# A change to a kernel

A Trainium2 kernel in raw Bass. Each change is traced through the code before it is run; then its result is given, and at the end why.

## The inputs

From the reference program:

~~~python
D_MODEL = 1024
BATCH = 1
SEQ = 256
DEPTH = 2
CHUNK = 64
N_MIXERS = 3
ROPE_THETA = 500000.0
EPS = 1e-6
NEG = -1e30
SWA_HEADS = 16
SWA_KV_HEADS = 2
SWA_HEAD_DIM = 64
SWA_WINDOW = 128
SWA_WINDOW_CHUNKS = SWA_WINDOW // CHUNK
SWA_ROT_DIM = SWA_HEAD_DIM // 4
SWA_QKV_DIM = (SWA_HEADS + 2 * SWA_KV_HEADS) * SWA_HEAD_DIM
SSM_D_INNER = 2 * D_MODEL
SSM_HEAD_DIM = 64
SSM_HEADS = SSM_D_INNER // SSM_HEAD_DIM
SSM_GROUPS = 8
SSM_STATE = 128
SSM_CONV = 4
SSM_BLOCK = CHUNK
SSM_CONV_DIM = SSM_D_INNER + 2 * SSM_GROUPS * SSM_STATE
SSM_IN_DIM = SSM_D_INNER + SSM_CONV_DIM + SSM_HEADS
MLA_HEADS = 16
MLA_Q_RANK = 768
MLA_KV_RANK = 256
MLA_NOPE_DIM = 64
MLA_ROPE_DIM = 32
MLA_V_DIM = 64
MLA_Q_BLOCK = 128
MLA_DOWN_DIM = MLA_Q_RANK + MLA_KV_RANK + MLA_ROPE_DIM
D_FF = 3584
N_EXPERTS = 8
TOP_K = 2
kernel_name = 'hybrid_swa_ssd_mla_moe_trunk'
~~~

The reference program's inputs, by name, type and shape:

~~~text
x: float32 [1, 256, 1024]
positions: int32 [1, 256]
ln_mix: float32 [2, 1024]
ln_ffn: float32 [2, 1024]
ln_final: float32 [1024]
swa_w_qkv: float32 [1, 1024, 1280]
swa_b_qkv: float32 [1, 1280]
swa_sinks: float32 [1, 16]
swa_w_o: float32 [1, 1024, 1024]
ssm_w_in: float32 [1, 1024, 6176]
ssm_conv_w: float32 [1, 4, 4096]
ssm_conv_b: float32 [1, 4096]
ssm_dt_bias: float32 [1, 32]
ssm_a_log: float32 [1, 32]
ssm_d: float32 [1, 32]
ssm_norm: float32 [1, 2048]
ssm_w_out: float32 [1, 2048, 1024]
mla_w_down: float32 [0, 1024, 1056]
mla_q_norm: float32 [0, 768]
mla_kv_norm: float32 [0, 256]
mla_w_uq: float32 [0, 768, 1536]
mla_w_ukv: float32 [0, 256, 2048]
mla_w_o: float32 [0, 1024, 1024]
ffn_w_gu: float32 [1, 1024, 7168]
ffn_w_down: float32 [1, 3584, 1024]
moe_w_router: float32 [1, 1024, 8]
moe_w_gu: float32 [1, 8, 1024, 7168]
moe_w_down: float32 [1, 8, 3584, 1024]
~~~

## The kernel

This version passes the check below. Parts that the changes do not touch are left out, as marked.

~~~python
import math
from contextlib import ExitStack
import numpy as np
import concourse.bass as bass
from concourse import mybir
ALU = mybir.AluOpType
ACT = mybir.ActivationFunctionType
F32 = mybir.dt.float32
F32R = mybir.dt.float32r
I32 = mybir.dt.int32
BF16 = mybir.dt.bfloat16
AXX = mybir.AxisListType.X
AXXY = mybir.AxisListType.XY
P = 128
T = 256
TT = T // P
D = 1024
KD = D // P
EPS = 1e-6
CH = 64
HEADS, KV, HD = 16, 2, 64
# ... lines 22 to 34 left out
CONV = 4
CT = (DI + 2 * G * N) // P
E = 8
RING = 6
SPLIT = 3
FAR = 4096.0
SLOT = 2048
QUAD = 32
CAP = 96
SMALL = 64
ROUNDS = -(-T // SMALL)
RANK_AT = (7, 0, 4, 1, 5, 2, 3, 6)
LARGE = 4
GROUPS = tuple(CAP // QUAD if r < LARGE else SMALL // QUAD for r in RANK_AT)
ROUND_ROWS = E * CAP
BLOCKS = 4
SETS = ((0, 512), (4 * 512, 384))
# ... lines 52 to 58 stand in the diff
    ctx = ExitStack()
    def sb(name, shape, dt=F32):
        align = ALIGN if math.prod(shape[1:]) >= ALIGN // 4 else 32
        return ctx.enter_context(nc.sbuf_tensor(name, shape, dt, align_bytes=align))
    def sem(name):
        return ctx.enter_context(nc.semaphore(name))
    with ctx:
# ... lines 66 to 94 left out
        def phase(**shapes):
            with ExitStack() as held:
                return [held.enter_context(nc.sbuf_tensor(name, [P, *s[0]], s[1], align_bytes=ALIGN))[:]
                        for name, s in shapes.items()]
# ... lines 99 to 102 left out
        decay_mov, decay_stat, after, ident_r = phase(
            decay_mov=((TT, REP, P), F32R), decay_stat=((2, 3, P), F32R), after=((P,), F32R), ident_r=((P,), F32R))
        hT, hT_hi, hT_lo = (sb(name, [P, KD, T], dt)[:] for name, dt in (("hT", F32), ("hT_hi", F32R), ("hT_lo", F32R)))
        slot_loaded = [sem(f"slot_loaded{r}") for r in range(RING)]
        hi_ready = sem("hi_ready")
        lo_ready = sem("lo_ready")
        chunk_used = sem("chunk_used")
        def loads_until(n):
            return sum(16 * len(stream[m]) for m in range(n % RING, n + 1, RING))
        e_loaded = [(slot_loaded[SLOT_OF[r]], loads_until(MOE0 - RING + SLOT_OF[r])) if SLOT_OF[r] < RING else
                    (sem(f"e_loaded{r}"), 0) for r in range(ERING)]
# ... lines 114 to 116 left out
        xs = sb("xs", [P, TT, D])
        ident = sb("ident", [P, P])
        tri = sb("tri", [P, P])
        tri_lt = sb("tri_lt", [P, P])
        ones = sb("ones", [P, P])
        jlt = sb("jlt", [P, E, E])
        invf = sb("invf", [P, NF])
        vT = sb("vT", [P, P])
# ... lines 125 to 132 left out
        pos_i = sb("pos_i", [P, TT], I32)
        st = sb("st", [P, 5, 8])
        trig = sb("trig", [P, 4, TT, 2 * NF])
        column = trig[:].rearrange("p a t f -> p (a t f)")
        sm = sb("sm", [P, TT, 4, HEADS])
        dts = sb("dts", [P, 12, 2 * SH])
# ... lines 139 to 159 stand in the diff
            oT_hi=((PAIRS, T), F32R), bias_q1=((512,), F32), mask_pair=((2 * CH,), BF16))
        oT_lo, = phase(oT_lo=((PAIRS, T), F32R))
# ... lines 162 to 172 left out
        _, _, e_last = phase(
            under_z=((G, TT, 256), F32), under_yT=((KI, T), F32), e_last=((SLOT,), F32))
        z, _, acc, Xdt, arg, yg_T, sq_acc, XC_last, U = phase(
            z=((G, TT, 256), F32), under_yT_lo=((KI, T), F32), acc=((4, T), F32),
            Xdt=((TT, REP * 64), F32), arg=((3, REP, P), F32), yg_T=((2, T), F32),
            sq_acc=((2, T), F32), XC_last=((4, T), F32), U=((4, T + 3), F32))
        XC = [xs[:, 0].rearrange("p (a b) -> p a b", b=T), xs[:, 1].rearrange("p (a b) -> p a b", b=T), XC_last]
# ... lines 180 to 204 stand in the diff
        def inv_of(q):
            return st[:, q, 6:8]
# ... lines 207 to 212 left out
        def rows_of(p):
            return GROUPS[p % E] * QUAD
# ... lines 215 to 227 left out
        x0_loaded, x1_loaded, ident_ready, gains0_loaded, gains0_T = map(
            sem, ("x0_loaded", "x1_loaded", "ident_ready", "gains0_loaded", "gains0_T"))
        gains0_sb, inv_ready = sem("gains0_sb"), sem("inv_ready")
        pos_loaded, vec_loaded, bc_loaded, bias_loaded, dtw_loaded = map(
            sem, ("pos_loaded", "vec_loaded", "bc_loaded", "bias_loaded", "dtw_loaded"))
        const_ready, vec_T, vec_sb = map(sem, ("const_ready", "vec_T", "vec_sb"))
        sq_done, var_done, sqrt_done, xs_done, xT_mm, hT_done, h_done = map(
            sem, ("sq_done", "var_done", "sqrt_done", "xs_done", "xT_mm", "hT_done", "h_done"))
        angle_done, trig_done, qkv_mm, qkv_sb, rope_done, qkT_mm, qkT_sb, s_mm, sm_sub, sm_exp = map(
            sem, ("angle_done", "trig_done", "qkv_mm", "qkv_sb", "rope_done", "qkT_mm", "qkT_sb", "s_mm",
                  "sm_sub", "sm_exp"))
        p_ready, pT_mm, pT_sb, o_mm, o_sb, wo_mm = map(
            sem, ("p_ready", "pT_mm", "pT_sb", "o_mm", "o_sb", "wo_mm"))
        fd_first, hn_done, hn_hi, hn_lo, inv_mm = map(sem, ("fd_first", "hn_done", "hn_hi", "hn_lo", "inv_mm"))
        f_gate, f_up, f_silu, f_h, f_T, f_Tsb = map(
            sem, ("f_gate", "f_up", "f_silu", "f_h", "f_T", "f_Tsb"))
        c_dt, c_nabs, c_e, c_u1, c_ln, c_ea, c_dtA, c_acol, c_z, c_zs = map(
            sem, ("c_dt", "c_nabs", "c_e", "c_u1", "c_ln", "c_ea", "c_dtA", "c_acol", "c_z", "c_zs"))
        c_dt_parts, c_dt_sb = sem("c_dt_parts"), sem("c_dt_sb")
        c_sums, c_sumsT, c_parts, c_stat, c_abx, c_exp0 = map(
            sem, ("c_sums", "c_sumsT", "c_parts", "c_stat", "c_abx", "c_exp0"))
        c_proj, c_u, c_pad, c_conv, c_xc, c_xT, c_cb, c_abc, c_xd, c_exp, c_m, c_y, c_yadd = map(
            sem, ("c_proj", "c_u", "c_pad", "c_conv", "c_xc", "c_xT", "c_cb", "c_abc", "c_xd",
# ... lines 251 to 267 stand in the diff
        block = ctx.enter_context(nc.Block())
        @block.sync
        def _(sp):
# ... lines 271 to 292 left out
            def expert_loads(at, e, a, b):
                for c in range(a, b):
                    sp.wait_ge(chunk_used, at * LAYER_CHUNKS + (MOE0 + c - ERING + 1))
# ... lines 296 to 309 left out
            sp.wait_ge(r_order, 1)
            rounds = sp.value_load(rounds_i[0:1, 0:1], min_val=1, max_val=ROUNDS)
            last = sp.snap(rounds * E - 1, min_val=E - 1, max_val=ROUNDS * E - 1)
            with sp.Fori(0, last) as it:
                here = sp.value_load(order_i[0:1, bass.ds(it % E, 1)], min_val=0, max_val=E - 1)
                expert_loads(it, here, ERING, LAYER_CHUNKS)
                following = sp.value_load(order_i[0:1, bass.ds(it % E + 1, 1)], min_val=0, max_val=E - 1)
# ... lines 317 to 319 left out
            for t in range(TT):
                sp.wait_ge(out_ready, t + 1)
                sp.dma_start(out[0, t * P:(t + 1) * P], xs[:, t]).then_inc(out_stored, 16)
            sp.wait_ge(out_stored, 16 * TT)
        @block.gpsimd
        def _(pool_e):
            pool_e.memset(ident[:], 0.0)
# ... lines 327 to 333 stand in the diff
            pool_e.memset(tri_lt[:], 1.0)
            pool_e.memset(ones[:], 1.0)
            pool_e.memset(jlt[:], 1.0)
            for i in range(NF):
                pool_e.memset(invf[:, i:i + 1], float(np.float32(THETA ** (-2.0 * i / ROT))))
# ... lines 339 to 349 left out
                pool_e.dma_start(dst, swa_b_qkv[0, a:a + dst.shape[-1]].partition_broadcast(P)).then_inc(bias_loaded, 16)
            for dst, src in ((sinks_in, swa_sinks), (dtb, ssm_dt_bias), (alog, ssm_a_log), (dsk, ssm_d)):
# ... lines 352 to 362 stand in the diff
            pool_e.drain()
            pool_e.memset(key_bias[:, 0:1], -FAR)
# ... lines 365 to 379 stand in the diff
                pool_e.wait_ge(c_yTsb, 2 * g + 2)
                pool_e.tensor_tensor(yg_T, yg_T, yg_T, ALU.mult)
# ... lines 382 to 394 stand in the diff
                act.dma_start(h[:, t], x[0, t * P:(t + 1) * P]).then_inc(loaded, 16)
            for a, src in ((0, ln_ffn), (16, ssm_norm), (32, ssm_conv_b)):
                rows = src.rearrange("l (k p) -> (l k) p", p=P)
                act.dma_start(vecs[a:a + rows.shape[0], :], rows).then_inc(vec_loaded, 16)
# ... lines 399 to 410 left out
            def ahead(n):
                while split[0] <= min(n, MOE0 - 1):
# ... lines 413 to 417 left out
                    act.activation(w_hi[:, m % SPLIT, 0:w], ring[:, m % RING, 0:w], ACT.Copy).then_inc(hi_ready, 1)
                    split[0] += 1
            def square(q, t):
                act.activation(xs[:, t, :], h[:, t, :], ACT.Square, accum_out=st[:, q, t:t + 1]).then_inc(sq_done, 1)
# ... lines 422 to 424 left out
            def norm_hi(q, pieces=range(4)):
                for i in pieces:
                    act.wait_ge(hT_done, 4 * q + i + 1)
                    part = (slice(None), slice((i % 2) * 4, (i % 2) * 4 + 4), slice((i // 2) * P, (i // 2 + 1) * P))
                    act.activation(hT_hi[part], hT[part], ACT.Copy).then_inc(hT_his, 1)
# ... lines 430 to 447 left out
            def heads_T(part):
                if part == 0:
                    act.wait_ge(qkT_mm, 1)
                    act.activation(kT.rearrange("p a (t n) -> p t a n", t=TT),
                                   bank[0][:].rearrange("p (t a n) -> p t a n", t=TT, a=KV), ACT.Copy).then_inc(qkT_sb, 1)
                for t in range(TT):
                    act.wait_ge(qkT_mm, 2 + 2 * part + t)
                    act.activation(qT[:, 4 * part:4 * part + 4, t * P:(t + 1) * P],
                                   bank[6 + t][:].rearrange("p (a b) -> p a b", b=P), ACT.Copy).then_inc(qkT_sb, 1)
            def exponentials(part, t):
                act.wait_ge(sm_sub, 2 * part + t + 1)
                act.activation(of_part(t, 2, part), of_part(t, 2, part), ACT.Exp)
                for p in range(2):
                    for i in range(4):
                        s = p * PAIRS + 4 * part + i
                        ins = act.activation(prob[:, t, s], bank[S_BANKS[part, t][p]][:, i * P:(i + 1) * P], ACT.Exp,
                                             scale=HD ** -0.5, bias=sm[:, t, 1, s:s + 1],
                                             accum_out=sm[:, t, 3, s:s + 1])
                ins.then_inc(sm_exp, 1)
            def weights_T(part, t):
                if part == 1:
                    act.wait_ge(o_mm, t + 1)
                for p in range(2):
                    act.wait_ge(pT_mm, 4 * part + 2 * t + p + 1)
                    s = p * PAIRS + 4 * t
                    act.activation(pT[:, s:s + 4, :], bank[S_BANKS[part, t][p]][:].rearrange("p (a b) -> p a b", b=P),
                                   ACT.Copy).then_inc(pT_sb, 1)
            def heads_out(part, t):
                act.wait_ge(o_mm, 2 * part + t + 1)
                act.activation(oT_hi[:, 4 * part:4 * part + 4, t * P:(t + 1) * P],
                               bank[O_BANK[part, t]][:].rearrange("p (a b) -> p a b", b=P), ACT.Copy).then_inc(o_sb, 1)
# ... lines 479 to 507 left out
            for j in range(NJ + 1):
# ... lines 509 to 517 left out
                if j >= 1:
                    for b in range(TT):
                        act.wait_ge(f_T, 2 * (j - 1) + b + 1)
                        act.activation(f_hT_hi[:, 4 * (j - 1):4 * j, b * P:(b + 1) * P],
                                       bank[4 + b][:].rearrange("p (a b) -> p a b", b=P),
                                       ACT.Copy).then_inc(f_This, 1)
# ... lines 524 to 542 left out
            for n in range(4):
                for t in range(TT):
                    i = 2 * n + t
                    ahead(Z0 + 2 * n + 3)
                    if n == 3:
                        act.wait_ge(hn_done, t + 1)
                        act.wait_ge(chunk_used, Z0 + 7 + t)
                        act.activation(hT_hi[:, 4 * t:4 * t + 4], hT[:, 4 * t:4 * t + 4], ACT.Copy).then_inc(hn_hi, 1)
                    act.wait_ge(*((c_z, n + 1), (chunk_used, Z0 + 2 * n + 2))[t])
                    act.activation(z[:, 2 * n:2 * n + 2, t], bank[i % 4][:].rearrange("p (g c) -> p g c", g=2),
                                   ACT.Silu, scale=inv_of(2)[:, t:t + 1]).then_inc(c_zs, 1)
            ahead(GR0 + 3)
            act.wait_ge(c_pad, 1)
            def decay_exponentials(g):
# ... lines 557 to 561 left out
                if g + 1 < G:
                    act.activation(decay_stat[:, (g + 1) % 2], decay_of, ACT.Copy,
                                   scale=of_group[:, g + 1:g + 2]).then_inc(c_stat, 1)
            for s in range(G + 2):
# ... lines 566 to 568 left out
                if s < G:
                    for i in range(2):
# ... lines 571 to 573 left out
                        for a in (2 * i, 2 * i + 1):
                            act.activation(acc[:, a], bank[i][:, (a % 2) * T:(a % 2 + 1) * T], ACT.Copy,
                                           scale=cwT[:, CONV - 1, tiles[a]:tiles[a] + 1])
                        if s >= 1:
                            act.wait_ge(c_conv, s)
                        act.activation(U[:, 2 * i:2 * i + 2, 3:], bank[i][:].rearrange("p (a b) -> p a b", b=T),
                                       ACT.Copy).then_inc(c_u, 1)
                    if s == 0:
                        act.wait_ge(c_parts, 1)
                        act.activation(decay_stat[:, 0], decay_of, ACT.Copy, scale=of_group[:, 0:1]).then_inc(c_stat, 1)
# ... lines 584 to 592 left out
                    for i, ct in enumerate(tiles):
                        act.activation(XC[s % 3][:, i], acc[:, i], ACT.Silu,
                                       bias=vT[:, 48 + ct:49 + ct]).then_inc(c_xc, 1)
# ... lines 596 to 601 left out
                if g >= 0:
                    act.wait_ge(c_gated, g + 1)
                    for k in range(2):
                        act.activation(yT_hi[:, 2 * g + k], yg_T[:, k], ACT.Copy,
                                       scale=vT[:, 32 + 2 * g + k:33 + 2 * g + k]).then_inc(c_yThi, 1)
# ... lines 607 to 613 left out
            act.dma_start(gain_row, ln_ffn[1].partition_broadcast(P)).then_inc(ffn_gain_loaded, 16)
# ... lines 615 to 619 left out
            for i in range(4):
                act.wait_ge(xT_mm, 12 + i + 1)
                part = (slice(None), slice((i % 2) * 4, (i % 2) * 4 + 4), slice((i // 2) * P, (i // 2 + 1) * P))
                act.activation(hT[part], bank[4 + i][:].rearrange("p (a b) -> p a b", b=P), ACT.Copy).then_inc(raw_T, 1)
            act.wait_ge(r_mm, 4)
            act.activation(logits_T, bank[0][0:96 + E, 0:T], ACT.Copy).then_inc(r_sb, 1)
            square(3, 1)
            act.wait_ge(var_done, 4)
            act.activation(st[:, 3, 4:6], st[:, 3, 2:4], ACT.Sqrt).then_inc(sqrt_done, 1)
            act.activation(root_table[:, 5:6], ones[:, 5:6], ACT.Exp)
            act.wait_ge(r_max, 1)
# ... lines 631 to 637 stand in the diff
            act.activation(root_table[:, 6:7], ones[:, 6:7], ACT.Silu)
            act.wait_ge(rows_ready, TT)
            act.dma_start(gain_row, ln_final.partition_broadcast(P)).then_inc(gain_loaded, 16)
            act.wait_ge(r_rounds, 1)
            rounds = act.value_load(rounds_i[0:1, 0:1], min_val=1, max_val=ROUNDS)
            def expert(it, p):
# ... lines 644 to 650 left out
                def hidden_T(s, banks):
                    act.wait_ge(m_T, it * (2 * E) + (2 * p + s + 1))
                    n = SETS[s][1] // P
                    for b in range(GROUPS[p]):
                        ins = act.activation(m_hTs[s][:, :, b], bank[banks[b]][:, 0:n * P].rearrange("p (a n) -> p a n", a=n),
                                             ACT.Copy)
# ... lines 657 to 674 stand in the diff
                        act.wait_ge(m_y, it * m_y_before(E) + (m_y_before(p) + b + 1))
                    else:
                        act.wait_ge(chunk_used, it * (E * LAYER_CHUNKS) + (MOE0 + (p + 1) * LAYER_CHUNKS))
                    if b == 0 and p > 0:
                        act.wait_ge(back_mm, it * (2 * TT * E) + 2 * TT * p)
                    for q in (2, 3):
                        quad, _, d, at = at_quad(p, 4 * b + q)
                        act.activation(yg[at, d * 256:(d + 1) * 256], bank[DOWN[b]][quad, 0:256], ACT.Copy
                                       ).then_inc(y_act, 1)
            with act.Fori(0, rounds) as it:
                for p in range(E):
                    expert(it, p)
                act.wait_ge(back_mm, it * (2 * TT * E) + 2 * TT * E)
            for n in range(2):
                for t in range(TT):
                    act.wait_ge(h_added, rounds * (2 * TT * E) + (2 * n + t + 1))
                    act.activation(xs[:, t, 512 * n:512 * (n + 1)], h[:, t, 512 * n:512 * (n + 1)], ACT.Square,
                                   accum_out=rt[:, 12, 2 * n + t:2 * n + t + 1]).then_inc(sq_final, 1)
# ... lines 693 to 695 left out
        def _(pe):
# ... lines 697 to 711 left out
            pe.transpose(bank[0][:, 0:16], gains0[0:16, :], ident[0:16, 0:16]).then_inc(gains0_T, 1)
# ... lines 713 to 750 left out
            pe.transpose(bank[7][:, P:2 * P], cwr[:], ident[:]).then_inc(vec_T, 1)
# ... lines 752 to 1075 left out
            ins.then_inc(r_logit, 1)
            turn(2, 8)
            pe.wait_ge(r_sel, 1)
            chosen = rt[:, 5].rearrange("p (t e) -> p t e", t=TT)
            pe.matmul(place[:, 0], tri_lt[:], chosen[:, 0, :], start=True, stop=True)
            pe.matmul(place[:, 1], ones[:], chosen[:, 0, :], start=True, stop=False)
            pe.matmul(place[:, 1], tri_lt[:], chosen[:, 1, :], start=False, stop=True).then_inc(r_cnt, 1)
            pe.matmul(counts, ones[:], chosen[:, 0, :], start=True, stop=False)
            pe.matmul(counts, ones[:], chosen[:, 1, :], start=False, stop=True).then_inc(r_cnt, 1)
            turn(2, 6)
# ... lines 1086 to 1095 stand in the diff
                groups = GROUPS[p]
                def have_e(c):
# ... lines 1098 to 1110 stand in the diff
                            quad = slice(q * QUAD, (q + 1) * QUAD)
                            ins = pe.matmul(bank[DOWN[n]][quad, 0:512], shares_T[0:rows_of(p - 1), t, quad],
# ... lines 1113 to 1123 stand in the diff
                        for a in range(SETS[s][1] // P):
                            ins = pe.transpose(bank[banks[b]][:, a * P:(a + 1) * P], m_hh[:, b, a * P:(a + 1) * P], ident[:])
                    ins.then_inc(m_T, 1)
                def up_or_gate(c, s, banks):
                    w, k = SETS[s][1], c % 8
                    have_e(c)
                    for b in range(groups):
                        for q in range(4):
                            quad, _, block_n, rows = at_quad(p, 4 * b + q)
# ... lines 1133 to 1136 left out
                def down(chunks):
                    for c in chunks:
                        have_e(32 + c)
                    for b in range(groups):
                        if chunks[0] == 0 and b == 2:
                            pe.wait_ge(m_h, it * (2 * E) + (2 * p + 2))
                        for c in chunks:
                            k0, k_n = down_tiles(c)
                            for k in range(k0, k0 + k_n):
                                hT_at, block_k, a = hidden_tile(k)
                                for q in range(4):
                                    quad, _, d, rows = at_quad(p, 4 * b + q)
                                    i = block_k * groups * QUAD + rows.start
                                    ins = pe.matmul(bank[DOWN[b]][quad, 0:256],
                                                    hT_at[:, a, i // P, i % P:i % P + QUAD],
                                                    e_slot(32 + c)[:, (k - k0) * D + d * 256:(k - k0) * D + (d + 1) * 256],
                                                    start=(k == 0), stop=(k == KF - 1), tile_position=(0, q * QUAD))
                            if b == groups - 1:
                                ins.then_inc(chunk_used, 1)
                        if chunks[-1] == 15 and b < groups - 1:
                            ins.then_inc(m_y, 1)
# ... lines 1158 to 1168 stand in the diff
                        pe.wait_ge(h_added, it * (2 * TT * E) + (2 * TT * p + k - 4))
                    up_or_gate(k, 0, GATE)
                    if p > 0 and k in (4, 6):
                        rows_back(k // 2 - 2)
                for k in range(KD):
                    up_or_gate(8 + k, 0, UP)
# ... lines 1175 to 1180 left out
                for k in range(KD):
                    up_or_gate(24 + k, 1, UP)
                if p > 0:
                    pe.wait_ge(h_added, it * (2 * TT * E) + (2 * TT * p + 2 * TT))
# ... lines 1185 to 1193 stand in the diff
                for chunks in down_groups(p):
                    down(chunks)
            with pe.Fori(0, rounds) as it:
                for p in range(E):
                    expert(it, p)
                pe.wait_ge(xg_sb, it * (2 * E) + (2 * E + 2))
                pe.wait_ge(shares_ready, it * E + E)
                for n in range(2):
                    pe.wait_ge(y_dve, it * y_before(E) + (6 + y_before(E - 1) + 2 * n + 2))
                    pe.wait_ge(y_act, it * y_before(E) + (6 + y_before(E - 1) + 2 * n + 2))
                    for t in range(TT):
                        pe.matmul(bank[2 * n + t][:], shares_T[0:rows_of(E - 1), t], yg[0:rows_of(E - 1), 512 * n:512 * (n + 1)],
                                  start=True, stop=True).then_inc(back_mm, 1)
                pe.wait_ge(h_added, it * (2 * TT * E) + (2 * TT * E + 2 * TT))
        @block.vector
        def _(dve):
# ... lines 1210 to 1230 left out
            def norm(q, gain_at):
                dve.wait_ge(sq_done, 2 * q + 2)
                i = root(q, D, st[:, q], var_done, sqrt_done, 1, q + 1)
                for t in range(TT):
                    dve.tensor_scalar(xs[:, t, :], h[:, t, :], i[:, t:t + 1], None, ALU.mult).then_inc(xs_done, 1)
# ... lines 1236 to 1261 left out
            def raw_gain(q, i, gain_at):
                dve.wait_ge(xT_mm, 4 * q + i + 1)
                k = gain_at + 4 * (i % 2)
                dve.tensor_tensor(hT[piece(i)], bank[4 + i][:].rearrange("p (a b) -> p a b", b=P),
                                  vT[:, k:k + 4].unsqueeze(2).to_broadcast([P, 4, P]), ALU.mult).then_inc(hT_done, 1)
            dve.wait_ge(gains0_T, 1)
            dve.tensor_copy(vT[:, 0:16], bank[0][:, 0:16]).then_inc(gains0_sb, 1)
# ... lines 1269 to 1290 left out
            inv = inverse(st[:, 0], sqrt_done, 1)
# ... lines 1292 to 1352 left out
            scale = HD ** -0.5
# ... lines 1354 to 1375 left out
            def out_lo(part, t):
                dve.wait_ge(o_sb, 2 * part + t + 1)
                at = (slice(None), slice(4 * part, 4 * part + 4), slice(t * P, (t + 1) * P))
# ... lines 1379 to 1478 left out
            dve.tensor_copy(dt_parts, bank[6][:, 0:T]).then_inc(c_dt_sb, 1)
# ... lines 1480 to 1516 left out
            for half in range(2):
                dve.tensor_tensor(hT[:, 4 * half:4 * half + 4], hT[:, 4 * half:4 * half + 4],
                                  bank[5][:, 0:T].unsqueeze(1).to_broadcast([P, 4, T]), ALU.mult).then_inc(hn_done, 1)
# ... lines 1520 to 1532 left out
            def decay_parts():
# ... lines 1534 to 1542 left out
                dve.tensor_scalar(left, left, lower, None, ALU.mult)
                dve.drain()
                dve.scalar_tensor_tensor(left, rounded, upper, left, ALU.mult, ALU.add)
# ... lines 1546 to 1552 stand in the diff
                dve.tensor_tensor(decay_mov, arg[:, 2, 0:TT].unsqueeze(2).to_broadcast([P, TT, REP, P]),
                                  of_head.unsqueeze(1).unsqueeze(3).to_broadcast([P, TT, REP, P]),
                                  ALU.mult).then_inc(c_parts, 1)
# ... lines 1556 to 1630 left out
            dve.wait_ge(r_logit, 1)
# ... lines 1632 to 1647 left out
            dve.tensor_scalar(r2[5], r2[3], 1.5, None, ALU.is_lt).then_inc(r_sel, 1)
            inv = inverse(st[:, 3], sqrt_done, 4)
            dve.wait_ge(column_ready, 1)
            dve.wait_ge(r_cnt, 1)
# ... lines 1652 to 1658 stand in the diff
            key, rank, small, reach, reach2, over, base, step = (rk[:, i] for i in range(8))
            rank_is = cmp8[:, 0].rearrange("p t j -> p (t j)")[:, 0:E * E].rearrange("p (e j) -> p e j", e=E)
            based = cmp8[:, 0].rearrange("p t j -> p (t j)")[:, E * E:2 * E * E].rearrange("p (e j) -> p e j", e=E)
            taken = cmp8[:, 1].rearrange("p t j -> p (t j)")[:, 0:E * E].rearrange("p (e j) -> p e j", e=E)
            dve.scalar_tensor_tensor(key, counts, float(E), key_bias[:], ALU.mult, ALU.add)
            dve.tensor_reduce(rt[:, 7, 0:TT], r3[0], AXX, ALU.max)
# ... lines 1665 to 1670 left out
            dve.tensor_tensor(r3[1], r3[1], inv.unsqueeze(2).to_broadcast([P, TT, E]), ALU.mult).then_inc(r_max, 1)
# ... lines 1672 to 1689 left out
            dve.tensor_scalar(rounds_i[:], rk[:, 8, 0:1], 1.0, None, ALU.add).then_inc(r_rounds, 1)
# ... lines 1691 to 1704 left out
            dve.tensor_copy(order_i[:, E:E + 1], rk[:, 9, 0:1]).then_inc(r_order, 1)
# ... lines 1706 to 1709 left out
            dve.scalar_tensor_tensor(r2[6], r2[14], 3 * CAP - 0.5, r2[6], ALU.is_gt, ALU.add)
# ... lines 1711 to 1713 left out
            dve.tensor_tensor(r3[6], r3[6], r3[9], ALU.add)
            dve.drain()
# ... lines 1716 to 1723 stand in the diff
                                         ALU.mult).then_inc(rows_ready, 1)
            dve.wait_ge(r_exp, 1)
            dve.tensor_tensor(r2[4], r2[2], r2[5], ALU.mult)
            dve.drain()
            dve.tensor_reduce(rt[:, 8, 0:TT], r3[4], AXX, ALU.add)
# ... lines 1729 to 1732 left out
            dve.tensor_reduce(gates[:], by_choice[:], AXX, ALU.add)
            dve.drain()
            dve.tensor_tensor(gates[:], gates[:], rt[:, 8, 0:TT].unsqueeze(1).to_broadcast([P, 2, TT]), ALU.mult)
            dve.sem_inc(y_dve, 6)
# ... lines 1737 to 1762 stand in the diff
                dve.tensor_tensor(hh, hh, bank[(2 * n + t) if p == E - 1 else DOWN[n]][:], ALU.add).then_inc(h_added, 1)
            def expert(it, p):
                def hidden(s, w):
                    dve.wait_ge(chunk_used, it * (E * LAYER_CHUNKS) + (MOE0 + p * LAYER_CHUNKS + 16 * s + 16))
                    dve.wait_ge(m_silu, it * (2 * E) + (2 * p + s + 1))
                    if s == 1:
                        dve.wait_ge(m_T, it * (2 * E) + (2 * p + 1))
# ... lines 1770 to 1788 stand in the diff
                    else:
                        dve.wait_ge(chunk_used, it * (E * LAYER_CHUNKS) + (MOE0 + (p + 1) * LAYER_CHUNKS))
                    for q in (0, 1):
                        quad, _, d, rows = at_quad(p, 4 * b + q)
                        dve.tensor_copy(yg[rows, d * 256:(d + 1) * 256], bank[DOWN[b]][quad, 0:256]).then_inc(y_dve, 1)
# ... lines 1794 to 1799 left out
            dve.wait_ge(sq_final, 4)
# ... lines 1801 to 1823 left out
~~~

## The check

Each version is built for the chip and then run in the instruction-level simulator with its race detector on. The run must end, and the outputs must be finite and agree with the reference within bounds. A version can fail by a data race, a semaphore race, a deadlock, NaN or inf, wrong values, a read of memory that it has not written, or a refusal by the build. The simulator fills memory that was never written with NaN and refuses most reads of bytes that still belong to an earlier tile.

## Change 1, to the kernel above

~~~diff
--- before.py
+++ after.py
@@ -52,7 +52,6 @@
 ERING = 16
 SLOT_OF = (13, 14, 15, 0, 1, 2, 3, 4, 5, 6, 7, 8, 9, 10, 11, 12)
 LAYER_CHUNKS = 48
-CLEARED = 2 * (ROUNDS * E * CAP // P + 1)
 def build(nc, x, positions, ln_mix, ln_ffn, ln_final, swa_w_qkv, swa_b_qkv, swa_sinks, swa_w_o,
           ssm_w_in, ssm_conv_w, ssm_conv_b, ssm_dt_bias, ssm_a_log, ssm_d, ssm_norm, ssm_w_out,
           ffn_w_gu, ffn_w_down, moe_w_router, moe_w_gu, moe_w_down, out):
@@ -139,21 +138,18 @@
         rt = sb("rt", [P, 16, TT * E])
         acol = dts[:, 10:12].rearrange("p a b -> p (a b)")
         root_table = sb("root_table", [P, 8])
-        zeros = sb("zeros", [P, 512])
+        decay_of = sb("decay_of", [P, 3, P])[:]
         choice = sb("choice", [P, 2, TT, E])
         by_choice = sb("by_choice", [P, 2, TT, E])
         gates = sb("gates", [P, 2, TT])
         slots = sb("slots", [P, 2, TT])
-        slots_i = sb("slots_i", [P, 2, TT], I32)
         rounds_i = sb("rounds_i", [P, 1], I32)
         order_i = sb("order_i", [P, E + 1], I32)
         rank_at = sb("rank_at", [P, E])
         base_at = sb("base_at", [P, E])
         number = sb("number", [P, E])
-        slot_at = sb("slot_at", [P, E])
         key_bias = sb("key_bias", [P, E])
         rk = sb("rk", [P, 12, E])
-        xg_rows = nc.dram_tensor("xg_rows", (ROUNDS * E + 1, CAP, D), F32).ap()
         qkv, kd, qT, kT, vmid, prob, pT, oT_hi, bias_q1, mask_pair = phase(
             qkv=((TT, QKV), F32), kd=((TT, KV, 2, HD), F32), qT=((PAIRS, T), F32), kT=((KV, T), F32),
             vmid=((KV * HD,), F32), prob=((TT, HEADS, P), F32), pT=((HEADS, P), F32),
@@ -180,25 +176,20 @@
         yT_hi, yT_lo = phase(yT_hi=((KI, T), F32R), yT_lo=((KI, T), F32R))
         skip = rt[:, 10]
         dt_parts = acc[:, 0]
-        m_sg, m_hh, m_hT_a, m_hT_b, xgT, sel_first, logits_T, _, xg, yg, gain_row, cmp8 = phase(
+        m_sg, m_hh, m_hT_a, m_hT_b, xgT, sel_first, logits_T, sel, gated, shares_T, _, yg, gain_row, cmp8 = phase(
             m_sg=((3, 512), F32), m_hh=((3, 512), F32), m_hT_a=((4, 3, P), F32), m_hT_b=((3, 3, P), F32),
-            xgT=((KD, CAP), F32), sel_first=((TT, P), F32), logits_T=((T,), F32), under_xg=((4224,), F32),
-            xg=((D,), F32), yg=((D,), F32), gain_row=((D,), F32), cmp8=((2, TT, E * E), F32))
+            xgT=((KD, CAP), F32), sel_first=((TT, SMALL), F32), logits_T=((T,), F32), sel=((TT, CAP), F32),
+            gated=((2, TT, CAP), F32), shares_T=((TT, P), F32), under_yg=((4224,), F32), yg=((D,), F32), gain_row=((D,), F32), cmp8=((2, TT, E * E), F32))
         m_hTs = (m_hT_a, m_hT_b)
         part_masks = sm[:].rearrange("p a b c -> p (a b c)")
         top, bot, not_bot, upper, lower = (part_masks[:, i:i + 1] for i in range(5))
         of_head, of_group, fold = part_masks[:, 8:8 + REP], part_masks[:, 16:16 + G], part_masks[:, 32:32 + SH]
-        decay_of = zeros[:, 0:3 * P].rearrange("p (b s) -> p b s", b=3)
         bank = [ctx.enter_context(nc.psum_tensor(f"bank{i}", [P, 512], F32)) for i in range(8)]
         GATE, UP, DOWN = (0, 1, 2), (3, 4, 5), (6, 7, 5)
         FIRST_AT = [(6, 0), (5, 0), (5, 1), (4, 0), (4, 1), (4, 2), (3, 0), (3, 1)]
         FIRST_DONE = (1, 2, 2, 3, 3, 3, 4, 4)
-        first_rows = [bank[b][:, P * a:P * a + CAP] for b, a in FIRST_AT]
+        first_rows = [bank[b][:, P * a:P * a + SMALL] for b, a in FIRST_AT]
         logits_T = logits_T[0:96 + E]
-        diag_slots, diag_gates = (xs[:, 0, 512 * i:512 * (i + 1)].rearrange("p (i t n) -> p i t n", i=2, t=TT) for i in range(2))
-        all_slots, all_gates = (xs[:, 1, 512 * i:512 * (i + 1)].rearrange("p (i t n) -> p i t n", i=2, t=TT) for i in range(2))
-        shares = xs[:, 0, 0:512].rearrange("p (i t n) -> p i t n", i=2, t=TT)
-        shares_T = xs[:, 0, 512:512 + T].rearrange("p (t n) -> p t n", t=TT)
         counts, place = bank[0][:, 0:E], bank[7][:, 0:2 * E].rearrange("p (t e) -> p t e", t=TT)
         def of_part(t, q, part):
             return sm[:, t, q].rearrange("p (a x i) -> p x a i", a=2, x=2)[:, part]
@@ -251,17 +242,15 @@
                   "c_exp", "c_m", "c_y", "c_yadd"))
         c_gated, c_sq, c_norm, c_var, c_sqrt, c_yTsb = map(
             sem, ("c_gated", "c_sq", "c_norm", "c_var", "c_sqrt", "c_yTsb"))
-        r_logit, r_max, r_exp, r_sel, r_cnt, r_rounds, r_order, r_slots = map(
-            sem, ("r_logit", "r_max", "r_exp", "r_sel", "r_cnt", "r_rounds", "r_order", "r_slots"))
+        r_logit, r_max, r_exp, r_sel, r_cnt, r_rounds, r_order = map(
+            sem, ("r_logit", "r_max", "r_exp", "r_sel", "r_cnt", "r_rounds", "r_order"))
         rwg_ready, column_ready, so_first, raw_T, r_mm, r_sb, sel_ready, first_mm = map(
             sem, ("rwg_ready", "column_ready", "so_first", "raw_T", "r_mm", "r_sb", "sel_ready", "first_mm"))
-        shares_ready, diag_ready, spread_mm, back_mm, h_added, sq_final = map(
-            sem, ("shares_ready", "diag_ready", "spread_mm", "back_mm", "h_added", "sq_final"))
-        rows_ready, rows_sent, xg_loaded, xg_T, xg_sb = map(
-            sem, ("rows_ready", "rows_sent", "xg_loaded", "xg_T", "xg_sb"))
+        shares_ready, pass_sel, shares_mm, back_mm, h_added, sq_final = map(
+            sem, ("shares_ready", "pass_sel", "shares_mm", "back_mm", "h_added", "sq_final"))
+        rows_ready, xg_mm, xg_sb = map(sem, ("rows_ready", "xg_mm", "xg_sb"))
         m_silu, m_h, m_T, m_Tsb, m_y, y_act, y_dve = map(
             sem, ("m_silu", "m_h", "m_T", "m_Tsb", "m_y", "y_act", "y_dve"))
-        zeros_ready, rows_cleared = map(sem, ("zeros_ready", "rows_cleared"))
         out_ready, out_stored = map(sem, ("out_ready", "out_stored"))
         ffn_gain_loaded, gain_loaded = map(sem, ("ffn_gain_loaded", "gain_loaded"))
         hT_his, hT_los, o_los, f_This, c_yThi = map(sem, ("hT_his", "hT_los", "o_los", "f_This", "c_yThi"))
@@ -327,7 +316,6 @@
             pool_e.drain()
             pool_e.affine_select(out=ident[:], in_=ident[:], compare_op=ALU.not_equal, fill=1.0, base=0,
                                  pattern=[[-1, P]], channel_multiplier=1).then_inc(ident_ready, 1)
-            pool_e.memset(zeros[:], 0.0).then_inc(zeros_ready, 1)
             pool_e.memset(mask_pair[:, 0:CH], 1.0)
             pool_e.memset(mask_pair[:, CH:], -1e30)
             pool_e.memset(tri[:], 1.0)
@@ -352,11 +340,9 @@
                 pool_e.dma_start(dst[:], src[0].partition_broadcast(P)).then_inc(bc_loaded, 16)
             pool_e.dma_start(rw[:], moe_w_router[0].rearrange("(k p) e -> p k e", p=P)).then_inc(bc_loaded, 16)
             pool_e.dma_start(dtw[:], block_of(ssm_w_in[0], 0, KD, C0 + G * N, SH)).then_inc(dtw_loaded, 16)
-            pool_e.wait_ge(zeros_ready, 1)
             pool_e.wait_ge(f_gate, 1)
-            pool_e.iota(base_at[:], [[CAP, E]], base=0, channel_multiplier=0, allow_small_or_imprecise_dtypes=True)
+            pool_e.iota(base_at[:], [[CAP, E]], base=-int(FAR), channel_multiplier=0, allow_small_or_imprecise_dtypes=True)
             pool_e.iota(number[:], [[1, E]], base=0, channel_multiplier=0, allow_small_or_imprecise_dtypes=True)
-            pool_e.iota(slot_at[:], [[CAP, E]], base=0, channel_multiplier=1, allow_small_or_imprecise_dtypes=True)
             pool_e.iota(key_bias[:], [[-1, E]], base=0, channel_multiplier=0, allow_small_or_imprecise_dtypes=True)
             for p, rank in enumerate(RANK_AT):
                 pool_e.memset(rank_at[:, p:p + 1], float(rank))
@@ -365,15 +351,6 @@
             pool_e.drain()
             pool_e.iota(column, [[1, P]], base=-int(FAR), channel_multiplier=0,
                         allow_small_or_imprecise_dtypes=True).then_inc(column_ready, 1)
-            xg_flat = xg_rows.rearrange("i p d -> (i p) d")
-            for i in range(ROUNDS * E * CAP // P):
-                for a in range(2):
-                    pool_e.dma_start(xg_flat[i * P:(i + 1) * P, 512 * a:512 * (a + 1)], zeros[:]
-                                     ).then_inc(rows_cleared, 16)
-            for a in range(2):
-                pool_e.dma_start(xg_rows[ROUNDS * E][:, 512 * a:512 * (a + 1)], zeros[0:CAP, :]
-                                 ).then_inc(rows_cleared, 16)
-            pool_e.wait_ge(rows_cleared, CLEARED * 16)
             pool_e.wait_ge(c_pad, 1)
             pool_e.memset(sq_acc, 0.0)
             for g in range(G):
@@ -382,13 +359,6 @@
                 pool_e.drain()
                 pool_e.tensor_tensor(sq_acc, sq_acc, yg_T, ALU.add).then_inc(c_sq, 1)
                 pool_e.drain()
-            pool_e.wait_ge(rows_ready, TT)
-            pool_e.wait_ge(r_slots, 1)
-            for t in range(TT):
-                for i in range(2):
-                    pool_e.indirect_dma_start(xg_rows.rearrange("i p d -> (i p) d"),
-                                              bass.IndirectOffsetOnAxis(slots_i[:, i, t:t + 1], 0),
-                                              xs[:, t], None).then_inc(rows_sent, 16)
         @block.scalar
         def _(act):
             for t, loaded in enumerate((x0_loaded, x1_loaded)):
@@ -631,7 +601,7 @@
             act.activation(rt[:, 2], rt[:, 1], ACT.Exp).then_inc(r_exp, 1)
             for k in range(KD):
                 act.wait_ge(first_mm, FIRST_DONE[k])
-                ins = act.activation(xgT[:, k], first_rows[k], ACT.Copy, scale=vT[:, 24 + k:25 + k])
+                ins = act.activation(xgT[:, k, 0:SMALL], first_rows[k], ACT.Copy, scale=vT[:, 24 + k:25 + k])
                 if k % 4 == 3:
                     ins.then_inc(xg_sb, 1)
             act.sem_inc(y_act, 6)
@@ -657,18 +627,15 @@
                     ins.then_inc(m_Tsb, 1)
                 rows = rows_of(p + 1)
                 gate(0, 512)
-                if p == 0:
-                    act.wait_ge(rows_sent, 16 * 2 * TT)
-                act.dma_start(xg[0:rows], xg_rows[it * E + (p + 1)][0:rows]).then_inc(xg_loaded, 16)
                 hidden_T(0, UP)
                 gate(1, 384)
                 hidden_T(1, GATE)
                 if p == E - 1:
                     load_roots(4)
                 for i in range(2):
-                    act.wait_ge(xg_T, it * (2 * E) + (2 * p + i + 1))
+                    act.wait_ge(xg_mm, it * (2 * E) + (2 * p + i + 1))
                     act.activation(xgT[:, 4 * i:4 * i + 4, 0:rows],
-                                   bank[UP[i]][:].rearrange("p (a n) -> p a n", a=4)[:, :, 0:rows],
+                                   bank[UP[i]][:, 0:4 * CAP].rearrange("p (a n) -> p a n", a=4)[:, :, 0:rows],
                                    ACT.Copy).then_inc(xg_sb, 1)
                 for b in range(GROUPS[p]):
                     if b < GROUPS[p] - 1:
@@ -1086,10 +1053,11 @@
             pe.wait_ge(sel_ready, 1)
             for k in range(KD):
                 for t in range(TT):
-                    ins = pe.matmul(first_rows[k], h[:, t, k * P:(k + 1) * P], sel_first[:, t, 0:CAP],
+                    ins = pe.matmul(first_rows[k], h[:, t, k * P:(k + 1) * P], sel_first[:, t],
                                     start=(t == 0), stop=(t == TT - 1))
                 if k in (0, 2, 5, 7):
                     ins.then_inc(first_mm, 1)
+            pe.wait_ge(rows_ready, TT)
             pe.wait_ge(r_rounds, 1)
             rounds = pe.value_load(rounds_i[0:1, 0:1], min_val=1, max_val=ROUNDS)
             def expert(it, p):
@@ -1098,13 +1066,22 @@
                     each = LAYER_CHUNKS // ERING * 16
                     loaded, before = e_loaded[c % ERING]
                     pe.wait_ge(loaded, it * (E * each) + (before + p * each + 16 * (c // ERING + 1)))
-                def rows_T():
+                def rows_next():
                     n = rows_of(p + 1)
+                    pe.wait_ge(pass_sel, it * E + (p + 1))
                     for k in range(KD):
-                        ins = pe.transpose(bank[UP[k // 4]][:, k % 4 * P:k % 4 * P + n], xg[0:n, k * P:(k + 1) * P],
-                                           ident[0:n, 0:n])
+                        for t in range(TT):
+                            ins = pe.matmul(bank[UP[k // 4]][:, k % 4 * CAP:k % 4 * CAP + n], xs[:, t, k * P:(k + 1) * P],
+                                            sel[:, t, 0:n], start=(t == 0), stop=(t == TT - 1))
                         if k % 4 == 3:
-                            ins.then_inc(xg_T, 1)
+                            ins.then_inc(xg_mm, 1)
+                def pass_shares():
+                    n = rows_of(p)
+                    for t in range(TT):
+                        for i in range(2):
+                            ins = pe.matmul(bank[UP[t]][0:n, 4 * CAP:512], gated[:, i, t, 0:n], ident[:],
+                                            start=(i == 0), stop=(i == 1))
+                    ins.then_inc(shares_mm, 1)
                 def rows_back(t):
                     for n in range(2):
                         for q in range(4):
@@ -1113,11 +1090,6 @@
                                             yg[0:rows_of(p - 1), 512 * n:512 * (n + 1)], start=True, stop=True,
                                             tile_position=(0, q * QUAD))
                         ins.then_inc(back_mm, 1)
-                def spread():
-                    pe.wait_ge(diag_ready, it + 1)
-                    for b, diag in ((6, diag_slots), (7, diag_gates)):
-                        ins = pe.matmul(bank[b][:], ones[:], diag.rearrange("p i t n -> p (i t n)"), start=True, stop=True)
-                    ins.then_inc(spread_mm, 1)
                 def hidden_T(s, banks):
                     pe.wait_ge(m_h, it * (2 * E) + (2 * p + s + 1))
                     for b in range(groups):
@@ -1158,11 +1130,9 @@
                 for k in range(KD):
                     if k % 4 == 0:
                         pe.wait_ge(xg_sb, it * (2 * E) + (2 * p + k // 4 + 1))
-                    if k == (1 if p == 1 else 4):
+                    if k == 4:
                         pe.wait_ge(y_act, it * y_before(E) + (6 + y_before(p)))
                         pe.wait_ge(y_dve, it * y_before(E) + (6 + y_before(p)))
-                    if p == 1 and k == 1:
-                        spread()
                     if p > 0 and k == 4:
                         pe.wait_ge(shares_ready, it * E + p)
                     if p > 0 and k in (4, 6):
@@ -1185,9 +1155,9 @@
                 down((0, 1))
                 down((2,))
                 down((3,))
-                pe.wait_ge(xg_loaded, it * (16 * E) + 16 * (p + 1))
                 hidden_T(1, GATE)
-                rows_T()
+                pass_shares()
+                rows_next()
                 for c in range(4, 8):
                     down((c,))
                 pe.wait_ge(m_Tsb, it * (2 * E) + (2 * p + 2))
@@ -1546,7 +1516,6 @@
                 dve.drain()
                 dve.tensor_copy(ident_r, ident[:])
                 dve.tensor_scalar(after, tri_lt[:], -float(2 ** 100), None, ALU.mult)
-                dve.wait_ge(rows_cleared, CLEARED * 16)
                 dve.tensor_scalar(decay_of, left, bot, top, ALU.mult, ALU.add)
                 dve.tensor_scalar(arg[:, 2, 0:TT], left[:, 0:TT], top, not_bot, ALU.mult, ALU.add)
                 dve.drain()
@@ -1652,7 +1621,7 @@
             dve.scalar_tensor_tensor(rt[:, 11, 0:TT], r3[5][:, :, 0], -FAR, place[:, :, 0], ALU.mult, ALU.add)
             dve.drain()
             for t in range(TT):
-                ins = dve.tensor_scalar(sel_first[:, t, 0:CAP], column[:, 0:CAP], rt[:, 11, t:t + 1], inv[:, t:t + 1], ALU.is_equal,
+                ins = dve.tensor_scalar(sel_first[:, t], column[:, 0:SMALL], rt[:, 11, t:t + 1], inv[:, t:t + 1], ALU.is_equal,
                                         ALU.mult)
             ins.then_inc(sel_ready, 1)
             dve.wait_ge(r_cnt, 2)
@@ -1716,8 +1685,6 @@
             dve.tensor_tensor(by_choice[:], choice[:], r3[6].unsqueeze(1).to_broadcast([P, 2, TT, E]), ALU.mult)
             dve.drain()
             dve.tensor_reduce(slots[:], by_choice[:], AXX, ALU.add)
-            dve.drain()
-            dve.tensor_copy(slots_i[:], slots[:]).then_inc(r_slots, 1)
             dve.wait_ge(ffn_gain_loaded, 16)
             for t in range(TT):
                 dve.scalar_tensor_tensor(xs[:, t], h[:, t], inv[:, t:t + 1], gain_row, ALU.mult,
@@ -1737,26 +1704,28 @@
             dve.sem_inc(h_added, 2 * TT)
             dve.wait_ge(r_rounds, 1)
             rounds = dve.value_load(rounds_i[0:1, 0:1], min_val=1, max_val=ROUNDS)
-            def spread(it):
-                dve.drain()
-                dve.wait_ge(rows_sent, 16 * 2 * TT)
+            def selections(p):
+                own, following = rows_of(p), rows_of(p + 1)
                 for i in range(2):
                     for t in range(TT):
-                        dve.tensor_scalar(diag_slots[:, i, t], ident[:], slots[:, i, t:t + 1], None, ALU.mult)
-                        ins = dve.tensor_scalar(diag_gates[:, i, t], ident[:], gates[:, i, t:t + 1], None, ALU.mult)
-                ins.then_inc(diag_ready, 1)
-            def spread_copies(it):
-                dve.wait_ge(spread_mm, it + 1)
-                for b, at in ((6, all_slots), (7, all_gates)):
-                    dve.tensor_copy(at.rearrange("p i t n -> p (i t n)"), bank[b][:])
-                dve.tensor_scalar(slots[:], slots[:], -float(ROUND_ROWS), None, ALU.add)
-                dve.drain()
-            def shares_of(p):
-                rows = slice(0, rows_of(p))
-                dve.scalar_tensor_tensor(shares[rows], all_slots[rows], slot_at[rows, p:p + 1], all_gates[rows],
-                                         ALU.is_equal, ALU.mult)
-                dve.drain()
-                dve.tensor_tensor(shares_T[rows], shares[rows, 0], shares[rows, 1], ALU.add).then_inc(shares_ready, 1)
+                        dve.tensor_scalar(gated[:, i, t, 0:own], column[:, 0:own], slots[:, i, t:t + 1],
+                                          gates[:, i, t:t + 1], ALU.is_equal, ALU.mult)
+                dve.drain()
+                dve.tensor_scalar(slots[:], slots[:], -float(CAP), None, ALU.add)
+                dve.drain()
+                for t in range(TT):
+                    dve.tensor_scalar(sel[:, t, 0:following], column[:, 0:following], slots[:, 0, t:t + 1], None,
+                                      ALU.is_equal)
+                dve.drain()
+                for t in range(TT):
+                    ins = dve.scalar_tensor_tensor(sel[:, t, 0:following], column[:, 0:following], slots[:, 1, t:t + 1],
+                                                   sel[:, t, 0:following], ALU.is_equal, ALU.add)
+                ins.then_inc(pass_sel, 1)
+            def shares_of(it, p):
+                dve.wait_ge(shares_mm, it * E + (p + 1))
+                for t in range(TT):
+                    ins = dve.tensor_copy(shares_T[0:rows_of(p), t], bank[UP[t]][0:rows_of(p), 4 * CAP:512])
+                ins.then_inc(shares_ready, 1)
             def added(it, p, n, t, b):
                 dve.wait_ge(back_mm, it * (2 * TT * E) + (2 * TT * p + b + 1))
                 hh = h[:, t, 512 * n:512 * (n + 1)]
@@ -1770,19 +1739,14 @@
                     for b in range(GROUPS[p]):
                         ins = dve.tensor_tensor(m_hh[:, b, 0:w], m_sg[:, b, 0:w], bank[UP[b]][:, 0:w], ALU.mult)
                     ins.then_inc(m_h, 1)
-                if p == 1:
-                    spread_copies(it)
-                    shares_of(0)
                 if p > 0:
                     for t in range(TT):
                         for n in range(2):
                             added(it, p - 1, n, t, 2 * t + n)
                 hidden(0, 512)
-                if p == 0:
-                    spread(it)
                 hidden(1, 384)
-                if p > 0:
-                    shares_of(p)
+                selections(p)
+                shares_of(it, p)
                 for b in range(GROUPS[p]):
                     if b < GROUPS[p] - 1:
                         dve.wait_ge(m_y, it * m_y_before(E) + (m_y_before(p) + b + 1))
~~~

### Trace

1. The hunks in diff order.
   - `CLEARED` goes.
   - `zeros` goes and `decay_of` becomes its own buffer. `slots_i`, `slot_at` and the DRAM tensor `xg_rows` go.
   - The phase list drops `under_xg` and `xg`. It gains `sel` (2x96), `gated` (2x2x96), `shares_T` (2x128) and `under_yg`; `sel_first` shrinks to 2x64.
   - `first_rows` becomes 64 wide. The `diag_*`, `all_*` and `shares` views of `xs` go.
   - Semaphores `pass_sel`, `shares_mm` and `xg_mm` arrive. `r_slots`, `diag_ready`, `spread_mm`, `rows_sent`, `xg_loaded`, `xg_T`, `zeros_ready` and `rows_cleared` go.
   - GpSimd loses the clearing, the scatter and their waits; `base_at` now starts at -4096.
   - ScalarE copies 64 columns of each first tile, stops loading `xg`, and reads `bank[UP[i]]` at a stride of 96.
   - TensorE gains the `rows_ready` wait, `rows_next` and `pass_shares`, and loses `spread` and `rows_T`.
   - VectorE gains `selections` and a new `shares_of`, and loses the spread work and the `rows_cleared` wait.

2. Values. `column` is an iota from -4096, and `base_at` is -4096 + 96·position. For a token in position 3, row 5, `slots` is -4096 + 293. Each `selections` call subtracts 96 after `gated`. At p=3, 288 has been taken off, giving -4091 = `column[5]`. All magnitudes are small integers, exact in fp32. A round subtracts 8·96 = 768 = `ROUND_ROWS`, so the next round starts correctly. The last position (p=7) builds `sel` for the following round's position 0. The arithmetic holds.

3. Widths. `GROUPS[0]` has rank 7, not below 4, so 64 // 32 = 2 and `rows_of(0)` = 64. First tiles of 64 columns cover it. For wider positions n = 96. `rows_next` uses `k % 4 * CAP`, columns 0 to 383, and the ScalarE view `[:, 0:4 * CAP]` with `a=4` matches. `pass_shares` uses columns 384 to 511, which is 128 columns, the size of `ident`. Shapes agree.

4. Space. Before `under_xg` the change removes 128 elements and adds 192 + 384 + 256 = 832, a net +704 before alignment. `xg` (1024) goes, so `yg` lies lower. Growth is small or negative. `decay_of` takes 384 elements against 512 for `zeros`. What older phases lie under `sel` and `gated` depends partly on lines left out; nothing printed shows a clash.

5. Removed waits. `decay_of` waited on `rows_cleared` only because it shared bytes with `zeros`; it now has its own tensor. `rows_sent` protected `xs` from being overwritten under the scatter. Now TensorE reads `xs` directly after `wait_ge(rows_ready, TT)`. Each of ScalarE's closing `Square`s into `xs` waits for `h_added` of its own block in the last position, which follows `back_mm`, which follows the last `rows_next`. Closed by that chain.

6. Reuse of `sel`: can VectorE overwrite it while `rows_next(p-1)` still reads? `selections(p)` follows `hidden(1, 384)`, whose `chunk_used` wait covers chunk 31 of position p. TensorE issues that chunk after `rows_next(p-1)`, and the Trainium skill's TensorE page states that matmuls complete in program order. Closed. For `gated`, the earlier `shares_mm` wait also closes the overwrite.

7. First read of `gated`: what orders `pass_shares` after its writer? VectorE, for each p, runs `hidden(1, 384)`, ending in `ins.then_inc(m_h, 1)`, and then `selections(p)`, which writes `gated[:, i, t, 0:own]`. Its only increment is `ins.then_inc(pass_sel, 1)` at the end. TensorE runs `hidden_T(1, GATE)`, `pass_shares()`, `rows_next()`. `hidden_T(1)` waits `m_h` at it·16 + 2p + 2. `pass_shares` holds no wait. `pass_sel` is waited only in `rows_next`, which comes afterwards.

8. By hand, it=0, p=0. `m_h` reaches 2 when `hidden(1)` finishes. VectorE then starts four writes into `gated`. TensorE passes `m_h` >= 2, issues the transposes, then matmuls reading `gated[:, 0, 0, 0:64]`. `pass_sel` may still be 0. No other wait lies between. The `m_h` increment belongs to an instruction before the writes, so it cannot cover them. For p=0 there is no older write under that name either.

9. Middle and last trips. At p=4, `m_h` 10 releases TensorE while `selections(4)` writes `gated`, last ordered at `pass_sel` 4. At p=7, `m_h` 16 does the same. The earlier `pass_sel` waits cover only positions before p. The read and the writes are unordered on every pass.

10. Banks: does `shares_of` read while TensorE writes the same bank? VectorE raises `pass_sel`, waits `shares_mm`, then copies `bank[UP[t]][0:rows, 4 * CAP:512]` from banks 3 and 4. TensorE, after `shares_mm`, needs only `pass_sel`, already raised, and writes `bank[UP[0]]` and then `bank[UP[1]]` from column 0. Nothing makes `rows_next` wait for `shares_ready`. The Trainium skill's PSUM page states that a TensorE write and a VectorE read in one bank and quadrant collide, even at disjoint columns. Banks 3 and 4, quadrants 0 and 1 at least, are exposed.

11. ScalarE after `xg_mm` reads banks 3 and 4 also without an order against the VectorE copy. The same page counts reads against reads between those two engines as a collision.

12. `shares_T` reuse: `shares_of(p)` follows the `added` calls, which wait `back_mm` for the previous position's reads; the reader waits `shares_ready` at it·8 + p. The counts match and each position increments once. The old `k == 1` case served only `spread`, and the `k == 4` wait still precedes the up writes into banks 3 and 4. No wait cycle appears: VectorE reaches `pass_sel` without needing `shares_mm` of the same position.

13. Weighing. The unordered `gated` read exists on every schedule from the first position on. The bank overlap in `UP[0]` and `UP[1]` is a second fault of the same class. If timing favoured TensorE, unwritten or stale bytes could be read, but the missing order itself is certain. The forecast is a data race report, first on `gated`.

Verdict before the run: it fails with a data race (chance of passing: 4 in 100).

### Result

The version failed with a data race.

~~~text
RaceCondition: Single-core race (core 0)
READ(gated) without proper synchronization with prior op WRITE(gated) which is DVE instruction #540, but this READ is only synchronized with DVE instructions through #539.
Prior Instruction I-12451 : DVE TensorScalarPtr out=[dt.float32@gated_set:[[384, 128], [1, 64]]] in=[dt.float32@trig_set:[[128, 128], [1, 64]], dt.float32@slots_set:[[4, 128], [1, 1]], dt.float32@gates_set:[[4, 128], [1, 1]]] op0=AluOpType.is_equal reverse0=False op1=AluOpType.mult reverse1=False apply_transpose=False is_tensor_scalar_addr=False is_scalar_tensor_tensor=False is_tensor_tensor_scan=False negate_second_output=False 
Current Instruction I-5921 :  PE Matmult out=[dt.float32@bank3_set+384:[[512, 64], [1, 128]]] in=[dt.float32@ident_set:[[128, 128], [1, 128]], dt.float32@gated_set:[[384, 128], [1, 64]]] start_tensor_calc=True stop_tensor_calc=False tile_size=(128, 64) tile_position=(0, 0) 
~~~

## Trying a fix

Steps 7 to 9 found it: the PE read I-5921 of `gated` into bank 3 covers DVE only through #539, while the write I-12451 is #540. The `pass_sel` wait must precede `pass_shares`. Steps 10 and 11 need `shares_ready` before `rows_next`.

~~~diff
--- before.py
+++ after.py
@@ -1069,5 +1069,5 @@
                 def rows_next():
                     n = rows_of(p + 1)
-                    pe.wait_ge(pass_sel, it * E + (p + 1))
+                    pe.wait_ge(shares_ready, it * E + (p + 1))
                     for k in range(KD):
                         for t in range(TT):
@@ -1077,4 +1077,5 @@
                             ins.then_inc(xg_mm, 1)
                 def pass_shares():
+                    pe.wait_ge(pass_sel, it * E + (p + 1))
                     n = rows_of(p)
                     for t in range(TT):
~~~

`pass_sel` rises after all writes of `gated` and `sel`, so one wait covers both readers. `shares_ready` at it·8 + p + 1 ends the VectorE copy before `rows_next` and the ScalarE read touch banks 3 and 4. No cycle appears: `selections` needs no later TensorE work, and `shares_of` needs only `shares_mm`, raised before the new wait. The remaining risk is a hidden clash of `sel`, `gated` or `shares_T` with an older phase in left-out lines. Chance of passing: 85 in 100.

The patched version passed the check.

The run confirms that the message is gone and that both waits are met; the patched version was not run on a chip. The patch cures the fault. It gives up the overlap of `pass_shares` with `selections`, and of `rows_next` with the copies into `shares_T`. The first writes to bank 3 now also wait for the bank 4 copy. No run tested the patch without the `shares_ready` wait, so its need is not proven by the check.

## Why change 1 failed

The rule comes from the message and the code: a semaphore raised before a write does not order that write. Before the change, `diag_ready` ordered the diagonal buffers for `spread`, and `shares_of` multiplied and added on VectorE alone.

A chip would be exposed too: the Trainium skill's architecture page says engines run independently unless a semaphore orders them, and calls unsynchronised access to the same memory a real hazard. TensorE could read old or half-written `gated` (not run).

The trace in hindsight. The forecast of a data race, first on `gated`, was right. Steps 7 and 8 decided it and hold. Step 2 rests on left-out lines for how `slots` is first formed, and step 4 for what lies under the new buffers; the pass of the patched version shows no clash there.

The result does not report steps 10 and 11, where the VectorE copy from banks 3 and 4 is unordered against TensorE writes and ScalarE reads. The patched version orders both: `rows_next` waits `shares_ready` at it·8 + p + 1 before its first matmul, and ScalarE reads only after `xg_mm`. That it passed also settles the wait-cycle doubt for its own order.

To carry over. When a change adds a buffer that one engine writes after an existing increment and another engine reads, check that the reader is ordered after an increment attached to the last write it needs, or to a later compute instruction or drain of the writing engine, and that this wait stands before the read and not in the next helper. Check too that, while one engine still copies from a quadrant of a PSUM bank, no other engine writes or reads that quadrant of the bank, even at other columns.
